# A change to a kernel

A Trainium2 kernel in raw Bass. Each change is traced through the code before it is run; then its result is given, and at the end why.

## The inputs

From the reference program:

~~~python
D_MODEL = 1024
BATCH = 1
SEQ = 256
DEPTH = 1
N_BRANCH = 4
BRANCH_W = D_MODEL // 4
POOL_WINDOWS = (2, 4, 8, 16)
POOL_GROUPS = len(POOL_WINDOWS)
POOL_GW = BRANCH_W // POOL_GROUPS
SG_HEADS = 4
SG_CHUNK = 128
SG_HD = BRANCH_W // SG_HEADS
CONV_WIDTH = 31
ATT_HEADS = 4
ATT_HD = BRANCH_W // ATT_HEADS
ATT_BLOCK = 128
COL_SIZES = (
    BRANCH_W,
    2 * BRANCH_W,
    2 * BRANCH_W,
    BRANCH_W,
    BRANCH_W,
    BRANCH_W,
    ATT_HEADS,
    N_BRANCH * D_MODEL,
)
COL_TOTAL = int(sum(COL_SIZES))
COL_SPLITS = tuple(int(i) for i in np.cumsum(COL_SIZES)[:-1])
N_EXPERTS = 64
TOP_K = 6
N_GROUPS = 8
TOPK_GROUPS = 4
EXPERT_FF = 256
SHARED_FF = 256
ROUTE_SCALE = 2.5
MOE_CHUNK = 128
EPS = 1e-6
N_MOD = 6
kernel_name = "hybrid_pool_sgmlp_conformer_fox_moe_adaln"
_drawn_inputs = setup_inputs
def setup_inputs(seed: int = 0) -> dict:
    key = jax.random.key(seed)
    ks = jax.random.split(key, 32)
    f32 = jnp.float32
    n = lambda i, shape: jax.random.normal(ks[i], shape, dtype=f32)
    L, D, E = DEPTH, D_MODEL, N_EXPERTS
    return {
        "x": n(0, (BATCH, SEQ, D)),
        "c": n(1, (BATCH, D)),
        "w_in": n(2, (L, D, COL_TOTAL)) * D ** -0.5,
        "b_f": 3.0 + 0.5 * n(3, (L, ATT_HEADS)),
        "pool_w": n(4, (L, POOL_GROUPS, POOL_GW, POOL_GW)) * POOL_GW ** -0.5,
        "pool_scale": 1.0 + 0.1 * n(5, (L, BRANCH_W)),
        "sg_ln_g": 1.0 + 0.1 * n(6, (L, BRANCH_W)),
        "sg_ln_b": 0.02 * n(7, (L, BRANCH_W)),
        "sg_w": n(8, (L, SG_HEADS, SG_CHUNK, SG_CHUNK)) * (0.5 * SG_CHUNK ** -0.5),
        "sg_b": 1.0 + 0.1 * n(9, (L, SG_HEADS, SG_CHUNK)),
        "conv_w": n(10, (L, CONV_WIDTH, BRANCH_W)) * CONV_WIDTH ** -0.5,
        "conv_b": 0.02 * n(11, (L, BRANCH_W)),
        "conv_ln_g": 1.0 + 0.1 * n(12, (L, BRANCH_W)),
        "conv_ln_b": 0.02 * n(13, (L, BRANCH_W)),
        "w_branch": n(14, (L, N_BRANCH, BRANCH_W, D)) * BRANCH_W ** -0.5,
        "w_out": n(15, (L, D, D)) * D ** -0.5,
        "mix_norm_g": 1.0 + 0.1 * n(16, (L, D)),
        "ffn_norm_g": 1.0 + 0.1 * n(17, (L, D)),
        "ada_w": n(18, (L, D, N_MOD * D)) * (0.5 * D ** -0.5),
        "ada_b": 0.02 * n(19, (L, N_MOD * D)),
        "router_w": n(20, (L, D, E)) * D ** -0.5,
        "router_bias": 0.01 * n(21, (L, E)),
        "exp_w1": n(22, (L, E, D, EXPERT_FF)) * D ** -0.5,
        "exp_w3": n(23, (L, E, D, EXPERT_FF)) * D ** -0.5,
        "exp_w2": n(24, (L, E, EXPERT_FF, D)) * EXPERT_FF ** -0.5,
        "shared_w1": n(25, (L, D, SHARED_FF)) * D ** -0.5,
        "shared_w3": n(26, (L, D, SHARED_FF)) * D ** -0.5,
        "shared_w2": n(27, (L, SHARED_FF, D)) * SHARED_FF ** -0.5,
        "final_norm_g": 1.0 + 0.1 * n(28, (D,)),
    }
def setup_inputs(seed=0):
    import zlib
    import numpy as np
    out = dict(_drawn_inputs(seed))
    spreads = {}
    factors = {'sg_ln_g': 3.095, 'sg_ln_b': 26.535, 'conv_b': 3.527, 'conv_ln_b': 3.761}
    for name, (base, spread) in spreads.items():
        noise = np.random.default_rng([zlib.crc32(name.encode()), seed]).standard_normal(out[name].shape)
        drawn = base * np.exp(spread * noise) if base else spread * noise
        out[name] = __import__('jax').numpy.asarray(drawn.astype(out[name].dtype))
    for name, factor in factors.items():
        out[name] = (out[name] * factor).astype(out[name].dtype)
    return out
~~~

## The kernel

This version passes the check below. Parts that the changes do not touch are left out, as marked.

~~~python
from contextlib import ExitStack
import concourse.bass as bass
from concourse import mybir
F32 = mybir.dt.float32
I32 = mybir.dt.int32
F32R = mybir.dt.float32r
ALU = mybir.AluOpType
ACT = mybir.ActivationFunctionType
AX = mybir.AxisListType.X
P = 128
D = 1024
T = 256
TB = T // P
KD = D // P
# ... lines 15 to 44 left out
LAG = 3
AHEAD = 2
N_GATE = 16
# ... lines 48 to 50 left out
def unit_plan():
    units = [("ada", i) for i in range(8)] + [("mix", i) for i in range(8)]
    for g in range(N_GATE):
# ... lines 54 to 64 left out
CONST = {"ident": 128, "upper": 128, "strict": 128, "ones": 256,
# ... lines 66 to 83 left out
def decoder_layer(nc, a, out):
    with ExitStack() as ctx:
        def sb(name, shape, dt=F32):
            return ctx.enter_context(nc.sbuf_tensor(name, shape, dt))
        def sem(name):
            return ctx.enter_context(nc.semaphore(name))
        def carver(region, size):
            at = [0]
            def carve(*shape, parts=P):
                n = 1
                for d in shape:
# ... lines 95 to 98 left out
                if len(shape) == 1:
                    return flat
                names = "abcd"[:len(shape)]
                pattern = "p (" + " ".join(names) + ") -> p " + " ".join(names)
                return flat.rearrange(pattern, **{x: d for x, d in zip(names, shape)})
# ... lines 104 to 110 left out
        hT = h2_hT[:, 2 * D:].rearrange("p (k t) -> p k t", k=KD)
# ... lines 112 to 114 left out
        part2 = sb("part2", [P, 2, 512])
# ... lines 116 to 139 left out
        probT = reg2[:, 0:HEADS * 384].rearrange("p (h t) -> p h t", h=HEADS)
        h2 = reg2[:, :].rearrange("p (b d) -> p b d", b=TB)
        reg3 = sb("reg3", [P, 2 * D])
        c3 = carver(reg3, 2 * D)
        zv, tv, zu, tu = c3(TB, BW), c3(TB, BW), c3(2, T), c3(2, T)
        gate_m, scale_f = reg3[:, 0:D], reg3[:, D:2 * D]
        final_g = scale_f
        reg4 = sb("reg4", [P, 2 * D])
# ... lines 148 to 155 stand in the diff
            ka = reg1[0:KA, D:2 * D].rearrange("p (h t) -> p h t", h=HEADS)
            merged = reg1[:, :].rearrange("p (k t) -> p k t", k=KD)
            W5 = 5 * (PP + T)
            reg5 = early("reg5", [P, W5])
            junk = reg5[:, 0:D]
            c5 = carver(reg5, W5)
            w2s, w4s, w8s = c5(2, PP + T), c5(2, PP + T), c5(PP + T)
            W6 = 8284
            reg6 = early("reg6", [P, W6])
# ... lines 165 to 169 left out
            sig_c = c6(2, T)
            mean_c, rs_c = sig_c[:, 0, :], sig_c[:, 1, :]
            zp = c6(2, PP + T)
            pooled = c6(2, T)
            sig = c6(LAG + 2, 2 * T)
# ... lines 175 to 177 left out
            v_sb = sig[:, 2, :].rearrange("p (b c) -> p b c", b=TB)
            par = early("par", [P, P_W])
            crep = early("crep", [P, KD, 32])
            csig = early("csig", [P, KD])
            cact = early("cact", [P, KD])
            ada_c = early("ada_c", [P, 4, 4])
            a_c = early("a_c", [P, KD])
            s_c = early("s_c", [P, KD])
# ... lines 186 to 191 stand in the diff
        give = sb("give", [P, 2, P], F32R)
        gate_parts = sb("gate_parts", [P, TB, 2, E], F32R)
        turner = sb("turner", [P, 2, P + 8], F32R)
        turned = const[:, C_AT["inv"]:C_AT["inv"] + 4 * P].rearrange("p (r j s) -> p r j s", r=2, j=2)
        h_part = [sb(f"h_part{i}", [P, TB, KD, P], F32R) for i in range(2)]
        hid_s = router[:, :, :].rearrange("p k e -> p (k e)").rearrange("p (t f) -> p t f", t=TB)
        sc_T = turned[:, 0, :, :]
        def gathered_at(parity, m, k):
# ... lines 200 to 205 left out
        gb2 = part2[:, 0, :]
        flat2 = part2[:, :, :].rearrange("p m n -> p (m n)")
        cr = carver(flat2, 2 * 512)
        score, sel, gt, eq = cr(TB, E), cr(TB, E), cr(TB, E), cr(TB, E)
        pre, picked, gates = cr(TB, E), cr(TB, E), cr(TB, E)
        cm = carver(gate_m, D)
        top = cm(TB, GROUPS, 8)
        gs, gt_g, eq_g, pre_g = (cm(TB, GROUPS) for _ in range(4))
        hidT_s = x_sb[:, 0, 0:4 * P].rearrange("p (b j t) -> p b j t", b=TB, j=2)
        spare_half = [gate_m, flat2]
        ch = carver(shift_f, D)
        sg1, th, hid = ch(FF), ch(FF), ch(FF)
        bank = [ctx.enter_context(nc.psum_tensor(f"bank{i}", [P, 512], F32)) for i in range(8)]
        B_UNIT = [0, 1]
        B_CAST = [3, 3, 3, 3, 3, 3, 3, 2]
        B_OUT = [0, 1, 2, 3]
        B_GATH, B_HID, B_Y = 4, 5, [6, 7]
        B_FIRST = [6, 3]
        B_SCORE = [0, 1]
        B_SHARED = [7, 4]
        landed = [sem(f"landed{s}") for s in range(SLOTS)]
        w13_landed = [sem(f"w13_landed{r}") for r in range(RING_PAIRS)]
        spare_landed = sem("spare_landed")
        w2_landed = [sem(f"w2_landed{r}") for r in range(RING_PAIRS)]
        w13_used = [sem(f"w13_used{r}") for r in range(RING_PAIRS)]
        w2_used = [sem(f"w2_used{r}") for r in range(RING_PAIRS)]
        names = """x_in const_in par_in misc_in late_in bias_in v_step a_step p_step
            final_in c_sig c_rep x_sq x_var x_rstd xn_done xT_done ada_done ada_read col_done acc_step ac_done h_done
            unit_done f_half f_tiled f_done f_read exp_f cum_done cum_rows  conv_done
            q_done k_done tv_done sigv_done v_var v_rstd vn_done tu_done sigu_done
# ... lines 236 to 242 stand in the diff
            sw2_gated x2_top give_read y0_done y_gated y_top y_low y_high pos_next sum_done x3_sq x3_var x3_rstd fin_done stored""".split()
        S = {n: sem(n) for n in names}
        unit_read = [sem(f"unit_read{b}") for b in range(2)]
        def cn(name, lo=0, hi=None):
            at = C_AT[name]
            return const[:, at + lo:at + (CONST[name] if hi is None else hi)]
        def pr(name, lo=0, hi=None):
            at = P_AT[name]
            return par[:, at + lo:at + (PARAM[name] if hi is None else hi)]
        ident = cn("ident")
# ... lines 253 to 256 left out
            def link(ins):
                count[0] += 1
                ins.then_inc(s, 1)
                eng.wait_ge(s, count[0])
            return link
        def source(u):
# ... lines 263 to 266 left out
            if kind in ("mix", "gate"):
                c = COL[MIX[i]] if kind == "mix" else COL["gate"] + (i % 4) * D + (i // 4) * 256
# ... lines 269 to 274 left out
        def used_up(u):
            kind, i = u
            return {"ada": (S["ada_done"], i + 1) if i < N_EARLY else (S["acc_done"], i - N_EARLY + 1), "mix": (S["unit_done"], i + 1), "gate": (S["unit_done"], 9 + i),
                    "branch": (S["branch_done"], 4 * i + 4), "out": (S["out_mm"], 4), "sw1": (S["sh_done"], TB),
# ... lines 279 to 281 left out
        block = ctx.enter_context(nc.Block())
        @block.sync
        def _(sp):
            sp.dma_start(x_sb[:, :, :], a["x"][0].rearrange("(b p) d -> p b d", p=P)).then_inc(S["x_in"], 16)
            for u in UNITS:
# ... lines 287 to 290 left out
                if len(src.shape) == 3:
                    dst = dst.rearrange("p (k n) -> p k n", k=src.shape[1])
# ... lines 293 to 310 left out
            for r in range(RING_PAIRS):
# ... lines 312 to 315 left out
                if r:
                    sp.wait_ge(S["acc_done"], N_GATE)
# ... lines 318 to 373 left out
        def _(act):
# ... lines 375 to 378 left out
            act.activation(csig[:, :], pr("c"), ACT.Sigmoid).then_inc(S["c_sig"], 1)
# ... lines 380 to 382 left out
            act.activation(ssq[:, 2:4], ssq[:, 0:2], ACT.Copy, scale=1.0 / D).then_inc(S["x_sq"], 1)
            act.wait_ge(S["x_var"], 1)
            act.activation(rstd[:, 2:4], rstd[:, 0:2], ACT.Sqrt).then_inc(S["x_rstd"], 1)
            for i in range(4):
                act.wait_ge(S["ada_done"], 2 * i + 2)
                act.activation(part[:, i, :], bank[i][:, :], ACT.Copy).then_inc(S["ada_read"], 1)
                if i % 2:
                    act.wait_ge(S["xT_done"], 2 * KD)
                    act.wait_ge(S["ac_done"], i + 1)
                    for k in (2 * i, 2 * i + 1):
                        act.activation(hT[:, k, :], bank[4 + k // 2][:, (k % 2) * 256:(k % 2 + 1) * 256], ACT.Identity,
                                       bias=s_c[:, k:k + 1], scale=a_c[:, k:k + 1]).then_inc(S["h_done"], 1)
            def read_unit(i):
                act.wait_ge(S["unit_done"], i + 1)
            def ub(i):
                return bank[B_UNIT[i % 2]]
            read_unit(0)
            act.activation(sig_c[:, :, :].rearrange("p j t -> p (j t)"), ub(0)[:, :], ACT.Sigmoid)\
               .then_inc(unit_read[0], 1)
            read_unit(2)
            act.wait_ge(S["f_half"], 1)
            act.activation(f_tiles[:, :], bank[7][:, 0:T], ACT.Copy).then_inc(S["f_tiled"], 1)
            act.wait_ge(S["zero_done"], 6)
            for h in range(HEADS):
                lo = 64 * (h % 2)
                ins = act.activation(qa[0:HD, h, :], ub(2)[lo:lo + HD, (h // 2) * T:(h // 2 + 1) * T], ACT.Copy,
                                     scale=HD ** -0.5)
                ins.then_inc(unit_read[0] if h == HEADS - 1 else S["q_done"], 1)
            act.wait_ge(S["f_read"], 2)
            link(act.activation(fz[:, 2, :], fz[:, 1, :], ACT.Exp, scale=-1.0))
            act.activation(fz[:, 1, :], fz[:, 2, :], ACT.Ln, bias=1.0).then_inc(S["exp_f"], 1)
            read_unit(3)
            for h in range(HEADS):
                lo = 64 * (h % 2)
                ins = act.activation(ka[0:HD, h, :], ub(3)[lo:lo + HD, (h // 2) * T:(h // 2 + 1) * T], ACT.Copy)
                ins.then_inc(unit_read[1] if h == HEADS - 1 else S["k_done"], 1)
            act.wait_ge(S["cum_done"], 2)
            act.dma_start(qa[HD:HD + 1, :, :], fz[:, 0:1, :]).then_inc(S["cum_rows"], 16)
            act.dma_start(ka[HD + 1:HD + 2, :, :], fz[:, 1:2, :]).then_inc(S["cum_rows"], 16)
            read_unit(4)
            act.activation(v_sb[:, :, :].rearrange("p b c -> p (b c)"), ub(4)[:, :], ACT.Copy)\
               .then_inc(unit_read[0], 1)
# ... lines 425 to 431 left out
            def probs_turned(h):
                act.wait_ge(S["pT_done"], h + 1)
                act.activation(probT[:, h, :], bank[4 + h][:, 0:384], ACT.Copy).then_inc(S["pT_read"], 1)
# ... lines 435 to 437 left out
            act.activation(zv[:, :, :].rearrange("p b c -> p (b c)"), ub(5)[:, :], ACT.Copy)\
               .then_inc(unit_read[1], 1)
# ... lines 440 to 442 left out
            act.activation(zu[:, :, :].rearrange("p b c -> p (b c)"), ub(6)[:, :], ACT.Copy)\
               .then_inc(unit_read[0], 1)
# ... lines 445 to 447 left out
            act.activation(zp[:, :, PP:PP + T], ub(7)[:, :].rearrange("p (j t) -> p j t", j=2), ACT.Copy)\
               .then_inc(unit_read[1], 1)
            act.wait_ge(S["tv_done"], 1)
            act.activation(tv[:, :, :], tv[:, :, :], ACT.Sigmoid).then_inc(S["sigv_done"], 1)
            act.wait_ge(S["tu_done"], 1)
            act.activation(tu[:, :, :], tu[:, :, :], ACT.Sigmoid).then_inc(S["sigu_done"], 1)
            probs_turned(2)
            probs_turned(3)
            act.wait_ge(S["v_var"], 1)
# ... lines 457 to 462 stand in the diff
                    act.wait_ge(S["gb_done"], g - LAG - 1)
                act.activation(sig[:, g % (LAG + 2), :], ub(g)[:, :], ACT.Sigmoid).then_inc(unit_read[g % 2], 1)
                if g == CONV_AT:
                    act.wait_ge(S["conv_var"], 1)
# ... lines 467 to 472 stand in the diff
                act.activation(sig[:, k % 2, :], x_sb[:, k // 2, cols], ACT.Square, scale=1.0 / 32, accum_out=ssq[:, 4 + k:5 + k])\
                   .then_inc(S["x2_sq"], 1)
            def root_2(tb):
                act.wait_ge(S["x2_var"], tb + 1)
                act.activation(rstd[:, 6 + tb:7 + tb], rstd[:, 4 + tb:5 + tb], ACT.Sqrt).then_inc(S["x2_rstd"], 1)
            def h2_turned(tb):
                for q in range(2):
                    act.wait_ge(S["h2T_done"], 2 * tb + q + 1)
                    act.activation(hT[:, 4 * q:4 * q + 4, tb * P:(tb + 1) * P],
                                   bank[OUT_BANK[2 * tb + q]][:, :].rearrange("p (k t) -> p k t", k=4), ACT.Copy)\
                       .then_inc(S["h2T_read"], 1)
            def leading(tb):
                act.activation(h_part[0][:, tb, :, :], h2[:, tb, :].rearrange("p (q k) -> p k q", k=KD), ACT.Copy)\
                   .then_inc(S["part_done"], 1)
            def score_halves(tb):
                act.wait_ge(S["sc_half"], tb + 1)
                act.activation(sc_T[:, tb, 0:P], bank[B_SCORE[tb]][:, 0:P], ACT.Copy).then_inc(S["sc_read"], 1)
# ... lines 490 to 496 stand in the diff
            h2_turned(0)
            leading(0)
            square_2(3)
            score_halves(0)
            root_2(1)
            scores(0)
            h2_turned(1)
# ... lines 504 to 506 left out
            def shared_sigmoid(tb):
                act.wait_ge(S["sh_done"], tb + 1)
                act.activation(hid_s[:, tb, :], bank[B_SHARED[tb]][:, 0:FF], ACT.Sigmoid).then_inc(S["sh_sig"], 1)
            shared_sigmoid(0)
            shared_sigmoid(1)
            for k in range(0, KD, 2):
                act.wait_ge(S["gathered"], k + 1)
                act.activation(gathered_row(0, k), bank[B_FIRST[0]][:, :].rearrange("p (m s) -> p m s", m=GROUP), ACT.Copy)\
                   .then_inc(S["gath_read"], 1)
            def body(use):
                for m in range(BODY_PAIRS):
                    n = use * BODY_PAIRS + m
                    r, step = m % 2, use * (BODY_PAIRS // 2) + m // 2
                    def copy_gathered(q):
                        act.wait_ge(S["gathered"], 2 * n + (KD + 1 + q))
                        act.activation(gathered_row(1 - m // GROUP, 2 * (m % GROUP) + q),
                                       bank[B_GATH][:, :].rearrange("p (m s) -> p m s", m=GROUP), ACT.Copy)\
                           .then_inc(S["gath_read"], 1)
                    act.wait_ge(w13_used[r], step + 1)
                    act.activation(sg1[:, :], bank[B_HID][:, 0:FF], ACT.Sigmoid).then_inc(S["sig1_done"], 1)
                    act.wait_ge(S["slot_gated"], 4 * n + 4)
                    act.activation(give[:, r, :], bank[B_Y[0]][:, 0:P], ACT.Copy)\
# ... lines 529 to 531 left out
                    act.activation(turned[:, r, :, :].rearrange("p k s -> p (k s)"), bank[B_HID][:, 0:2 * P], ACT.Copy)\
# ... lines 533 to 535 left out
                    act.activation(y_part[0][:, 0:512], bank[B_Y[0]][:, :], ACT.Copy).then_inc(S["y_top"], 1)
                    act.wait_ge(S["y_gated"], 2 * n + 2)
                    act.activation(y_part[0][:, 512:D], bank[B_Y[1]][:, :], ACT.Copy).then_inc(S["y_top"], 1)
# ... lines 539 to 542 left out
            act.activation(hidT_s[:, :, :, :].rearrange("p b j t -> p (b j t)"), bank[B_GATH][:, :], ACT.Copy)\
# ... lines 544 to 557 left out
        def _(dve):
# ... lines 559 to 569 left out
            for i in range(4):
# ... lines 571 to 576 left out
                else:
                    link(dve.tensor_tensor(ada_c[:, i, :], ada_c[:, i, :], pr("scale_b")[:, at], ALU.add))
                    dve.scalar_tensor_tensor(out=a_c[:, at], in0=ada_c[:, i, :], scalar=1.0, in1=pr("mix_g")[:, at],
                                             op0=ALU.add, op1=ALU.mult).then_inc(S["ac_done"], 1)
                    dve.wait_ge(S["ac_done"], i + 1)
                    dve.wait_ge(S["xT_done"], 2 * KD)
                    for k in (2 * i - 2, 2 * i - 1):
                        dve.tensor_scalar(hT[:, k, :], bank[4 + k // 2][:, (k % 2) * 256:(k % 2 + 1) * 256], a_c[:, k:k + 1],
                                          s_c[:, k:k + 1], ALU.mult, ALU.add).then_inc(S["h_done"], 1)
# ... lines 586 to 591 stand in the diff
            dve.tensor_tensor(glu[:, :, PAD:PAD + T], bank[1][:, :].rearrange("p (j t) -> p j t", j=2),
                              sig_c[:, :, :], ALU.mult).then_inc(unit_read[1], 1)
            dve.wait_ge(S["f_done"], 1)
            dve.tensor_scalar(fz[:, 0, :], bank[7][0:HEADS, T:2 * T], par[0:HEADS, P_AT["b_f"]:P_AT["b_f"] + 1], None,
                              ALU.add).then_inc(S["f_read"], 1)
            dve.wait_ge(S["f_read"], 1)
            dve.scalar_tensor_tensor(out=fz[:, 1, :], in0=fz[:, 0, :], scalar=-1.0, in1=fz[:, 0, :],
                                     op0=ALU.mult, op1=ALU.max).then_inc(S["f_read"], 1)
            dve.wait_ge(S["exp_f"], 1)
            link(dve.scalar_tensor_tensor(out=fz[:, 2, :], in0=fz[:, 0, :], scalar=0.0, in1=fz[:, 1, :],
                                          op0=ALU.min, op1=ALU.subtract))
            dve.tensor_tensor_scan(fz[:, 0, :], const[0:HEADS, C_AT["ones"]:C_AT["ones"] + T], fz[:, 2, :], 0.0,
                                   ALU.mult, ALU.add).then_inc(S["cum_done"], 1)
            dve.wait_ge(S["cum_done"], 1)
            dve.tensor_scalar(fz[:, 1, :], fz[:, 0, :], -1.0, None, ALU.mult).then_inc(S["cum_done"], 1)
            dve.wait_ge(unit_read[1], 1)
            def conv_taps(first, last):
                for i in range(first, last):
                    for j in range(2):
                        w = pr("conv_w", j * TAPS + i, j * TAPS + i + 1)
                        src = glu[:, j, i:i + T]
                        if i:
                            dve.wait_ge(S["conv_done"], 2 * i + j - 1)
                            ins = dve.scalar_tensor_tensor(out=conv[:, j, :], in0=src, scalar=w, in1=conv[:, j, :],
                                                           op0=ALU.mult, op1=ALU.add)
                        else:
                            ins = dve.tensor_scalar(conv[:, j, :], src, w, pr("conv_b", j, j + 1), ALU.mult, ALU.add)
                        ins.then_inc(S["conv_done"], 1)
            def accumulate(i):
                m, half = i // 2, i % 2
                u = ("ada", N_EARLY + i)
                w = unit(u).rearrange("p (k n) -> p k n", k=4)
# ... lines 624 to 630 stand in the diff
                        dve.wait_ge(S["acc_step"], 4 * i + q)
                        ins = dve.scalar_tensor_tensor(out=acc, in0=w[:, q, :], scalar=at, in1=acc, op0=ALU.mult, op1=ALU.add)
                    else:
                        ins = dve.tensor_scalar(acc, w[:, q, :], at, None, ALU.mult)
                    ins.then_inc(S["acc_step"], 1)
                dve.wait_ge(S["acc_step"], 4 * i + 4)
                dve.sem_inc(S["acc_done"], 1)
            conv_taps(0, CONV_FIRST)
            def mask_and_max(h):
# ... lines 640 to 642 left out
                dve.tensor_tensor(logit[:, h % 2, :], bank[4 + h][:, 0:384], cn("mask"), ALU.add)\
# ... lines 644 to 668 left out
            dve.wait_ge(unit_read[1], 3)
            gelu_inner(tv[:, :, :], zv[:, :, :]).then_inc(S["tv_done"], 1)
            dve.wait_ge(unit_read[0], 4)
# ... lines 672 to 680 left out
            dve.wait_ge(unit_read[1], 4)
# ... lines 682 to 685 left out
            inv = cn("inv").rearrange("p (j t) -> p j t", j=2)
# ... lines 687 to 691 left out
            dve.tensor_tensor(pooled[:, :, :], pooled[:, :, :], zp[:, :, PP:], ALU.subtract).then_inc(S["pooled_done"], 1)
            dve.wait_ge(S["v_rstd"], 1)
            for tb in range(TB):
                link(dve.tensor_scalar(zv[:, tb, :], zv[:, tb, :], mv[:, tb, 0:1], rstd[:, 14 + tb:15 + tb],
                                       ALU.subtract, ALU.mult))
# ... lines 697 to 708 left out
            def conv_norm_1():
                dve.wait_ge(S["csum_done"], 1)
                link(dve.tensor_scalar(mean_c[:, :], bank[7][:, 0:T], 1.0 / BW, None, ALU.mult))
                for j in range(2):
                    link(dve.tensor_tensor(conv[:, j, :], conv[:, j, :], mean_c[:, :], ALU.subtract))
# ... lines 714 to 718 left out
            def merge(g):
                dc, n = g // 4, g % 4
                dve.wait_ge(unit_read[g % 2], g // 2 + 5)
                dve.wait_ge(S["branch_done"], g + 1)
                dst = merged[:, 2 * dc:2 * dc + 2, :].rearrange("p k t -> p (k t)")
                o = dst if n == 0 else gb[:, :]
                if n and 3 * dc + n > 1:
                    dve.wait_ge(S["merged_done"], 3 * dc + n - 1)
                dve.tensor_tensor(o, bank[4 + g % 2][:, :], sig[:, g % (LAG + 2), :], ALU.mult).then_inc(S["gb_done"], 1)
                if n:
                    dve.wait_ge(S["gb_done"], g + 1)
                    dve.tensor_tensor(dst, dst, gb[:, :], ALU.add).then_inc(S["merged_done"], 1)
# ... lines 731 to 737 stand in the diff
                if m // 2 == 1:
                    link(ins)
# ... lines 740 to 745 stand in the diff
            accumulate(1)
            dve.wait_ge(S["conv_rstd"], 1)
            for j in range(2):
                link(dve.tensor_tensor(conv[:, j, :], conv[:, j, :], mean_c[:, :], ALU.mult))
                dve.tensor_scalar(conv[:, j, :], conv[:, j, :], pr("conv_g", j, j + 1), pr("conv_beta", j, j + 1),
                                  ALU.mult, ALU.add).then_inc(S["conv_n"], 1)
            dve.wait_ge(S["conv_sig"], 1)
# ... lines 753 to 764 stand in the diff
                if k == 0:
                    dve.wait_ge(S["cast_read"], 6)
                if k:
                    dve.wait_ge(S["x2_done"], k)
                link(dve.tensor_tensor(gb[:, :], bank[OUT_BANK[k]][:, :], gate_m[:, cols], ALU.mult))
                dve.tensor_tensor(x_sb[:, tb, cols], x_sb[:, tb, cols], gb[:, :], ALU.add).then_inc(S["x2_done"], 1)
                dve.wait_ge(S["x2_done"], k + 1)
                link(dve.tensor_tensor(h2[:, tb, cols], x_sb[:, tb, cols], scale_f[:, cols], ALU.mult))
            def norm_2(tb):
                dve.wait_ge(S["x2_sq"], 2 * tb + 2)
                link(dve.tensor_scalar(rstd[:, 4 + tb:5 + tb], ssq[:, 4 + 2 * tb:5 + 2 * tb], ssq[:, 5 + 2 * tb:6 + 2 * tb], EPS,
                                       ALU.add, ALU.add))
                dve.reciprocal(rstd[:, 4 + tb:5 + tb], rstd[:, 4 + tb:5 + tb]).then_inc(S["x2_var"], 1)
                dve.wait_ge(S["x2_rstd"], tb + 1)
                dve.scalar_tensor_tensor(out=h2[:, tb, :], in0=h2[:, tb, :], scalar=rstd[:, 6 + tb:7 + tb],
                                         in1=shift_f[:, :], op0=ALU.mult, op1=ALU.add).then_inc(S["h2_done"], 1)
            def trailing(tb):
                dve.wait_ge(S["part_done"], tb + 1)
# ... lines 783 to 788 stand in the diff
            trailing(0)
            residual_2(3)
            norm_2(1)
            def pick(tb, vals, n, k, m_gt, m_eq, m_pre):
                link(dve.max(top8[:, tb, :], vals))
                kth = top8[:, tb, k - 1:k].to_broadcast([P, n])
                link(dve.tensor_tensor(m_gt, vals, kth, ALU.is_gt))
# ... lines 796 to 798 left out
                link(dve.tensor_tensor_scan(m_pre, cn("ones", 0, n), m_eq, 0.0, ALU.mult, ALU.add))
# ... lines 800 to 815 left out
            iota = cn("iota").unsqueeze(1).to_broadcast([P, 2, CAP])
            iota_2 = cn("iota").unsqueeze(1).unsqueeze(1).to_broadcast([P, TB, 2, CAP])
# ... lines 818 to 828 left out
            def passes_needed():
                link(dve.tensor_reduce(most[:, 2:3], most[:, 0:2], AX, ALU.max))
                link(dve.tensor_tensor(over[:, :], most[:, 2:3].to_broadcast([P, 3]), cn("thr"), ALU.is_gt))
# ... lines 832 to 874 left out
            link(dve.tensor_tensor(gate_parts[:, :, 1, :], gates[:, :, :], gate_parts[:, :, 0, :], ALU.subtract))
# ... lines 876 to 880 left out
            def body(use):
                for m in range(BODY_PAIRS):
# ... lines 883 to 901 left out
                    for hf in range(2):
# ... lines 903 to 910 left out
                        dve.tensor_tensor(y_part[1][:, cols], bank[B_Y[hf]][:, :], y_part[0][:, cols], ALU.subtract)\
# ... lines 912 to 914 left out
            dve.wait_ge(S["cast_read"], 8)
# ... lines 916 to 944 left out
        def _(pe):
            def mm(o, lhsT, rhs, start=True, stop=True):
                return pe.matmul(o, lhsT, rhs, start=start, stop=stop, skip_group_check=True)
# ... lines 948 to 950 left out
            def ada(i):
# ... lines 952 to 954 left out
                for q in range(4):
                    ins = mm(bank[i // 2][32 * q:32 * q + 32, :], crep[:, 4 * (i % 2) + q, :], w[:, q, :], i % 2 == 0, i % 2 == 1)
                ins.then_inc(S["ada_done"], 1)
            def columns(i):
                pe.wait_ge(S["ada_read"], i + 1)
                for c in range(4):
                    ins = pe.transpose(bank[i][:, c * P:(c + 1) * P], part[:, i, c * P:(c + 1) * P], ident)
                ins.then_inc(S["col_done"], 1)
# ... lines 963 to 965 left out
            for tb in range(TB):
                pe.wait_ge(S["xn_done"], tb + 1)
                for k in range(KD):
                    pe.transpose(bank[4 + k // 2][:, (k % 2) * T + tb * P:(k % 2) * T + (tb + 1) * P],
                                 xn[:, tb, k * P:(k + 1) * P], ident).then_inc(S["xT_done"], 1)
            columns(0)
            ada(3)
# ... lines 973 to 980 stand in the diff
                ready(u)
                if i >= 2:
                    pe.wait_ge(unit_read[i % 2], i // 2)
                return bank[B_UNIT[i % 2]], unit(u).rearrange("p (k n) -> p k n", k=KD)
            def forget_sum():
                pe.wait_ge(S["f_tiled"], 1)
                mm(bank[7][0:HEADS, T:2 * T], cn("fold_f"), f_tiles[:, :]).then_inc(S["f_done"], 1)
            def channels(i, u, between=None):
                b, w = begin_unit(i, u)
                for m in range(2):
                    if m and between:
                        between()
                    for k in range(KD):
                        ins = mm(b[:, m * T:(m + 1) * T], w[:, k, m * P:(m + 1) * P], hT[:, k, :], k == 0, k == KD - 1)
                ins.then_inc(S["unit_done"], 1)
            def tokens(i, u):
                b, w = begin_unit(i, u)
                for tb in range(TB):
                    for k in range(KD):
                        ins = mm(b[:, tb * BW:(tb + 1) * BW], hT[:, k, tb * P:(tb + 1) * P], w[:, k, :], k == 0, k == KD - 1)
                ins.then_inc(S["unit_done"], 1)
            def logits(h):
                b = bank[4 + h]
                mm(b[:, 0:P], qa[:, h, 0:P], ka[:, h, 0:P])
                mm(b[:, P:P + T], qa[:, h, P:T], ka[:, h, :]).then_inc(S["logits_done"], 1)
            def turn_probs(h):
                pe.wait_ge(S["prob_done"], 2 * h + 2)
# ... lines 1008 to 1015 stand in the diff
            for k in range(KD):
                ins = mm(bank[7][32 * (k % 4):32 * (k % 4) + 32, 0:T], wf[:, k, :], hT[:, k, :], k < 4, k >= 4)
            ins.then_inc(S["f_half"], 1)
            channels(3, ("mix", 3), forget_sum)
            tokens(4, ("mix", 4))
            pe.wait_ge(unit_read[0], 2)
            pe.wait_ge(unit_read[1], 2)
            pe.wait_ge(S["cum_rows"], 32)
            for h in range(HEADS):
                logits(h)
            tokens(5, ("mix", 5))
            channels(6, ("mix", 6))
            turn_probs(0)
            turn_probs(1)
            channels(7, ("mix", 7))
            turn_probs(2)
            turn_probs(3)
            def attend():
                pe.wait_ge(unit_read[0], 3)
                for h in range(HEADS):
# ... lines 1036 to 1038 left out
                    mm(bank[4][lo:lo + HD, c:c + P], v_sb[:, 0, vh], probT[:, h, 0:P])
                    mm(bank[4][lo:lo + HD, c + P:c + T], v_sb[:, 0, vh], probT[:, h, P:T], True, False)
                    ins = mm(bank[4][lo:lo + HD, c + P:c + T], v_sb[:, 1, vh], probT[:, h, T:T + P], False, True)
                ins.then_inc(S["av_done"], 1)
            def spatial():
                pe.wait_ge(S["vn_done"], TB)
                pe.wait_ge(S["sgw_done"], HEADS)
                for h in range(HEADS):
                    lo, c = 64 * (h % 2), (h // 2) * T
                    for tb in range(TB):
                        ins = mm(bank[5][lo:lo + HD, c + tb * P:c + (tb + 1) * P], zv[:, tb, h * HD:(h + 1) * HD],
                                 sgw[:, h, :])
                ins.then_inc(S["sg_done"], 1)
            def pool_linear():
                pe.wait_ge(S["pooled_done"], 1)
                for j in range(2):
                    ins = mm(bank[6][:, j * T:(j + 1) * T], pool_w[:, j, :], pooled[:, j, :])
                ins.then_inc(S["pool_mm"], 1)
            def channel_sum(b, src, done):
# ... lines 1058 to 1068 stand in the diff
                if n == 0:
                    ready(("branch", dc))
                if g < 4:
                    pe.wait_ge(*[(S["pool_y"], 2), (S["sg_y"], 1), (S["conv_y"], 1), (S["av_y"], 1)][n])
                if g == 0:
                    pe.wait_ge(S["av_y"], 1)
                if g >= 2:
                    pe.wait_ge(S["gb_done"], g - 1)
                w = unit(("branch", dc)).rearrange("p (n j d) -> p n j d", n=NB, j=2)
                for m in range(2):
                    for j in range(2):
                        ins = mm(b[:, m * T:(m + 1) * T], w[:, n, j, m * P:(m + 1) * P], y[:, n, j, :], j == 0, j == 1)
                ins.then_inc(S["branch_done"], 1)
            for g in range(N_GATE):
                channels(8 + g, ("gate", g))
                if g == 0:
                    attend()
                if g == 1:
                    spatial()
                    pool_linear()
                if g == CONV_AT - 1:
                    pe.wait_ge(S["conv_done"], 2 * TAPS)
                    channel_sum(bank[7], conv, S["csum_done"])
                if g == CONV_AT:
# ... lines 1093 to 1105 stand in the diff
                    for k in range(4):
                        ins = pe.transpose(bank[OUT_BANK[2 * tb + q]][:, k * P:(k + 1) * P],
                                           h2[:, tb, 4 * q + k::KD], ident)
                    ins.then_inc(S["h2T_done"], 1)
            for i in range(4):
                ready(("out", i))
            for k in range(4):
                tb, hf = k // 2, k % 2
                if k == 0:
                    pe.wait_ge(S["conv_var"], 1)
                    pe.wait_ge(S["conv_c"], 1)
                if k == 2:
                    pe.wait_ge(S["gb_done"], N_GATE)
                if k == 3:
                    turn_h2(0)
                for j in range(KD):
                    pe.wait_ge(S["merged_done"], 3 * (j // 2 + 1))
                    w = unit(("out", j // 2))
# ... lines 1124 to 1130 stand in the diff
                    pe.wait_ge(S["late_in"], 32)
                for k in range(0, KD, 2):
                    for c in range(2):
                        ins = mm(bank[B_SCORE[tb]][E * c:E * c + E, 0:P], router[:, k + c, :], hT[:, k + c, tb * P:(tb + 1) * P],
                                 k == 0, k == KD - 2)
                ins.then_inc(S["sc_half"], 1)
            def route_sum(tb):
                pe.wait_ge(S["sc_read"], tb + 1)
                mm(bank[B_SCORE[tb]][:, P:P + E], sc_T[:, tb, 0:P], cn("fold")).then_inc(S["sc_mm"], 1)
# ... lines 1140 to 1143 left out
            def shared_hidden(tb, first, last):
                for k in range(first, last):
                    ins = mm(bank[B_SHARED[tb]][:, :].rearrange("p (w f) -> p w f", w=2), hT[:, k, tb * P:(tb + 1) * P],
# ... lines 1147 to 1149 left out
            def rank(tb):
                pe.wait_ge(S["picked_done"], tb + 1)
                mm(bank[B_SCORE[tb]][:, 256:256 + E], cn("strict"), picked[:, tb, :])
                mm(bank[B_SCORE[tb]][:, 256 + E:256 + 2 * E], cn("ones", 0, P), picked[:, tb, :]).then_inc(S["rank_done"], 1)
            def gather(group, k, to=B_GATH):
                for tb in range(TB):
                    rows = bank[to][:, :].rearrange("p (m t s) -> p m t s", m=GROUP, t=TB)[:, :, tb, :]
                    for i in range(2):
                        ins = mm(rows, h_part[i][:, tb, k, :], take[:, group, :, tb, :], i == 0, i == 1)
# ... lines 1159 to 1182 left out
            def scatter(b, hf, start=False, stop=False):
                for i in range(2):
                    for tb in range(TB):
                        side = slice(2 * CAP * tb, 2 * CAP * (tb + 1))
                        ins = mm(bank[B_OUT[2 * tb + hf]][:, :], give[side, b, :], y_part[i][side, hf * 512:(hf + 1) * 512],
                                 start and i == 0, stop and i == 1)
                return ins
            def body(use):
                for m in range(BODY_PAIRS):
# ... lines 1192 to 1203 left out
                    for k in range(KD):
                        for q in range(4):
                            side = slice(CAP * q, CAP * (q + 1))
                            w_k = spare_w[:, :, k, :] if spared and q % 2 == 0 else w13[:, q % 2, :, k, :]
                            ins = mm(bank[B_HID][side, :].rearrange("p (w f) -> p w f", w=2),
# ... lines 1209 to 1213 left out
                    mm(bank[B_Y[0]][:, 0:P + 8], take[:, parity, gm, :, :], turner[:, r, :]).then_inc(S["gate_mm"], 1)
# ... lines 1215 to 1219 left out
                    if opening:
                        pe.wait_ge(S["cast_read"], 8)
# ... lines 1222 to 1234 left out
                    for hf in range(2):
                        for j in range(2):
                            for q in range(4):
                                side = slice(CAP * q, CAP * (q + 1))
                                w2 = spare_half[j] if spared and q % 2 == 0 else ring[:, 6 * r + 4 + q % 2, j * D:(j + 1) * D]
                                ins = mm(bank[B_Y[hf]][side, :], turned[:, r, j, side], w2[:, hf * 512:(hf + 1) * 512], j == 0, j == 1)
# ... lines 1241 to 1249 left out
            for k in range(4):
                tb, hf = k // 2, k % 2
                ins = mm(bank[B_OUT[k]][:, :], ident, x_sb[:, tb, hf * 512:(hf + 1) * 512], False, False)
# ... lines 1253 to 1256 left out
            for k in range(4):
                tb, hf = k // 2, k % 2
                for j in range(2):
                    mm(bank[B_OUT[k]][:, :], hidT_s[:, tb, j, :],
# ... lines 1261 to 1271 left out
def constants():
# ... lines 1273 to 1278 left out
    c["ones"][:] = 1
# ... lines 1280 to 1313 left out
def kernel(**inputs):
# ... lines 1315 to 1324 left out
    aps = {n[:-5]: nc.dram_tensor(n, v.shape, mybir.dt.from_np(v.dtype), kind="ExternalInput").ap()
# ... lines 1326 to 1330 left out
~~~

## The check

Each version is built for the chip and then run in the instruction-level simulator with its race detector on. The run must end, and the outputs must be finite and agree with the reference within bounds. A version can fail by a data race, a semaphore race, a deadlock, NaN or inf, wrong values, a read of memory that it has not written, or a refusal by the build. The simulator fills memory that was never written with NaN and refuses most reads of bytes that still belong to an earlier tile.

## Change 1, to the kernel above

~~~diff
--- before.py
+++ after.py
@@ -148,8 +148,8 @@
         prob = reg4[:, 0:HEADS * 384].rearrange("p (h t) -> p h t", h=HEADS)
         gate_f, shift_f = reg4[:, 0:D], reg4[:, D:2 * D]
         with ExitStack() as mixing:
-            def early(name, shape):
-                return mixing.enter_context(nc.sbuf_tensor(name, shape, F32))
+            def early(name, shape, dt=F32):
+                return mixing.enter_context(nc.sbuf_tensor(name, shape, dt))
             reg1 = early("reg1", [P, 2 * D])
             xn = reg1[:, :].rearrange("p (b d) -> p b d", b=TB)
             qa = reg1[0:KA, 0:D].rearrange("p (h t) -> p h t", h=HEADS)
@@ -186,6 +186,8 @@
             nmax = early("nmax", [P, HEADS, 2])
             psum_p = early("psum_p", [P, HEADS, 2])
             rden = early("rden", [P, HEADS, 2])
+            ones_r = early("ones_r", [P, P], F32R)
+            cast_part = early("cast_part", [P, 2, 256], F32R)
             fz = sig[0:HEADS, 3:5, :].rearrange("p a t -> p (a t)")[:, 0:3 * T].rearrange("p (r t) -> p r t", r=3)
         y_part = [sb(f"y_part{i}", [P, D], F32R) for i in range(2)]
         take = sb("take", [P, 2, GROUP, TB, 2 * CAP], F32R)
@@ -236,7 +238,7 @@
             sgw_done sg_done sg_y pooled_done pool_mm pool_y zero_done
             csum_done conv_c cvar_done conv_var conv_rstd conv_n conv_sig conv_y
             logits_done logit_done exp_done prob_done pT_done pT_read av_done av_y
-            gb_done merged_done branch_done acc_done cast_done cast_read out_mm
+            gb_done merged_done branch_done acc_done cast_top cast_rest cast_done cast_read out_mm
             x2_done x2_sq x2_var x2_rstd h2_done h2T_done h2T_read
             part_done rest_done sc_half sc_read sc_mm score_done picked_done rank_done npass_done sh_done sh_sig sh_hid sh_T sh_TT sw2_in
             take_built pair_gates gate_mm slot_gated gathered gath_read first_read sig1_done th_done hid_done turn_done turn_read
@@ -457,6 +459,12 @@
             act.activation(rstd[:, 14:16], rstd[:, 12:14], ACT.Sqrt).then_inc(S["v_rstd"], 1)
             act.wait_ge(S["av_done"], 1)
             act.activation(y[:, 3, :, :].rearrange("p j t -> p (j t)"), bank[4][:, :], ACT.Copy).then_inc(S["av_y"], 1)
+            def cast_top(c):
+                act.wait_ge(S["acc_done"], 2 * (c // 2) + 2)
+                if c:
+                    act.wait_ge(S["cast_done"], c)
+                act.activation(cast_part[:, 0, :], part2[:, c // 2 % 2, (c % 2) * 256:(c % 2 + 1) * 256], ACT.Copy)\
+                   .then_inc(S["cast_top"], 1)
             for g in range(N_GATE):
                 read_unit(8 + g)
                 if g >= LAG + 2:
@@ -467,6 +475,8 @@
                     act.activation(mean_c[:, :], rs_c[:, :], ACT.Sqrt).then_inc(S["conv_rstd"], 1)
                     act.wait_ge(S["conv_n"], 2)
                     act.activation(sq_c[:, :, :], conv[:, :, :], ACT.Sigmoid).then_inc(S["conv_sig"], 1)
+                if g >= LAG:
+                    cast_top(g - LAG)
             def square_2(k):
                 cols = slice((k % 2) * 512, (k % 2 + 1) * 512)
                 act.wait_ge(S["x2_done"], k + 1)
@@ -490,7 +500,10 @@
             def scores(tb):
                 act.wait_ge(S["sc_mm"], tb + 1)
                 act.activation(score[:, tb, :], bank[B_SCORE[tb]][:, P:P + E], ACT.Sigmoid).then_inc(S["score_done"], 1)
+            cast_top(N_GATE - 3)
+            cast_top(N_GATE - 2)
             square_2(0)
+            cast_top(N_GATE - 1)
             square_2(1)
             root_2(0)
             square_2(2)
@@ -586,6 +599,7 @@
             dve.wait_ge(S["misc_in"], 32)
             for h in range(HEADS):
                 dve.tensor_tensor(sgw[:, h, :], sgw[:, h, :], cn("upper"), ALU.mult).then_inc(S["sgw_done"], 1)
+            link(dve.tensor_copy(ones_r[:, :], cn("ones", 0, P)))
             dve.wait_ge(S["unit_done"], 2)
             dve.wait_ge(unit_read[0], 1)
             dve.wait_ge(S["p_step"], 1)
@@ -624,7 +638,7 @@
                 acc = part2[:, m % 2, :]
                 dve.wait_ge(landed[SLOT[u]], 16 * (FILLS[u] + 1))
                 if half == 0 and m >= 2:
-                    dve.wait_ge(S["cast_done"], m - 1)
+                    dve.wait_ge(S["cast_rest"], 2 * (m - 1))
                 for q in range(4):
                     at = cact[:, 4 * half + q:4 * half + q + 1]
                     if half or q:
@@ -731,7 +745,7 @@
             def cast_out(m):
                 cols = slice((m % 2) * 512, (m % 2 + 1) * 512)
                 dst = [gate_m, scale_b, shift_f, gate_f][m // 2][:, cols]
-                dve.wait_ge(S["cast_done"], m + 1)
+                dve.wait_ge(S["cast_done"], 2 * m + 2)
                 if m == 0:
                     dve.wait_ge(S["bias_in"], 80)
                 ins = dve.tensor_tensor(dst, bank[B_CAST[m]][:, :], dst, ALU.add)
@@ -740,6 +754,10 @@
                     ins = dve.scalar_tensor_tensor(out=scale_f[:, cols], in0=dst, scalar=1.0, in1=scale_f[:, cols],
                                                    op0=ALU.add, op1=ALU.mult)
                 ins.then_inc(S["cast_read"], 1)
+            def cast_rest(c):
+                dve.wait_ge(S["cast_top"], c + 1)
+                dve.tensor_tensor(cast_part[:, 1, :], part2[:, c // 2 % 2, (c % 2) * 256:(c % 2 + 1) * 256], cast_part[:, 0, :],
+                                  ALU.subtract).then_inc(S["cast_rest"], 1)
             conv_norm_1()
             accumulate(0)
             conv_norm_2()
@@ -753,12 +771,15 @@
             dve.tensor_tensor(y[:, 2, :, :], conv[:, :, :], sq_c[:, :, :], ALU.mult).then_inc(S["conv_y"], 1)
             for g in range(N_GATE):
                 merge(g)
+                if g not in (N_GATE - 3, N_GATE - 1):
+                    cast_rest(min(g, N_GATE - 3))
                 if g % 2 and g >= 3:
                     cast_out((g - 3) // 2)
                 if g + AHEAD < N_GATE - 2:
                     accumulate(g + AHEAD)
             accumulate(N_GATE - 2)
             accumulate(N_GATE - 1)
+            cast_rest(N_GATE - 2)
             def residual_2(k):
                 tb, cols = k // 2, slice((k % 2) * 512, (k % 2 + 1) * 512)
                 dve.wait_ge(S["out_mm"], k + 1)
@@ -783,6 +804,7 @@
                 dve.tensor_tensor(h_part[1][:, tb, :, :], h2[:, tb, :].rearrange("p (q k) -> p k q", k=KD),
                                   h_part[0][:, tb, :, :], ALU.subtract).then_inc(S["rest_done"], 1)
             residual_2(0)
+            cast_rest(N_GATE - 1)
             residual_2(1)
             norm_2(0)
             residual_2(2)
@@ -973,8 +995,8 @@
             ada(4)
             columns(1)
             ada(5)
+            columns(2)
             ada(6)
-            columns(2)
             ada(7)
             columns(3)
             def begin_unit(i, u):
@@ -1008,8 +1030,15 @@
                 for q in range(3):
                     ins = pe.transpose(bank[4 + h][:, q * P:(q + 1) * P], prob[:, h, q * P:(q + 1) * P], ident)
                 ins.then_inc(S["pT_done"], 1)
-            pe.wait_ge(S["h_done"], 8)
-            channels(0, ("mix", 0))
+            pe.wait_ge(S["h_done"], KD // 2)
+            b, w = begin_unit(0, ("mix", 0))
+            for half in range(2):
+                if half:
+                    pe.wait_ge(S["h_done"], KD)
+                for m in range(2):
+                    for k in range(half * (KD // 2), (half + 1) * (KD // 2)):
+                        ins = mm(b[:, m * T:(m + 1) * T], w[:, k, m * P:(m + 1) * P], hT[:, k, :], k == 0, k == KD - 1)
+            ins.then_inc(S["unit_done"], 1)
             channels(1, ("mix", 1))
             channels(2, ("mix", 2))
             pe.wait_ge(S["misc_in"], 32)
@@ -1058,11 +1087,14 @@
                 for j in range(2):
                     ins = mm(b[:, 0:T], cn("ones", 0, P), src[:, j, :], j == 0, j == 1)
                 ins.then_inc(done, 1)
-            def cast(m):
-                pe.wait_ge(S["acc_done"], 2 * m + 2)
-                if m:
+            def cast(c):
+                m, half = c // 2, c % 2
+                pe.wait_ge(S["cast_rest"], c + 1)
+                if m and not half:
                     pe.wait_ge(S["cast_read"], min(m, 6))
-                mm(bank[B_CAST[m]][:, :], cn("ones", 0, P), part2[:, m % 2, :]).then_inc(S["cast_done"], 1)
+                for i in range(2):
+                    ins = mm(bank[B_CAST[m]][:, half * 256:(half + 1) * 256], ones_r[:, :], cast_part[:, i, :], i == 0, i == 1)
+                ins.then_inc(S["cast_done"], 1)
             def branch(g):
                 dc, n = g // 4, g % 4
                 b = bank[4 + g % 2]
@@ -1093,13 +1125,14 @@
                     pe.wait_ge(S["conv_c"], 1)
                     pe.wait_ge(S["pool_y"], 2)
                     channel_sum(bank[6], sq_c, S["cvar_done"])
-                if g % 2 and g >= 5:
-                    cast((g - 5) // 2)
+                if g > LAG:
+                    cast(g - LAG - 1)
                 if g >= LAG:
                     branch(g - LAG)
             for g in range(N_GATE - LAG, N_GATE):
                 branch(g)
-            cast(6)
+                if g != N_GATE - 2:
+                    cast([N_GATE - 4, None, N_GATE - 3][g - (N_GATE - LAG)])
             def turn_h2(tb):
                 pe.wait_ge(S["h2_done"], tb + 1)
                 for q in range(2):
@@ -1124,7 +1157,8 @@
                     ins = mm(bank[OUT_BANK[k]][:, :], merged[:, j, tb * P:(tb + 1) * P],
                              w[:, (j % 2) * D + hf * 512:(j % 2) * D + (hf + 1) * 512], j == 0, j == KD - 1)
                 ins.then_inc(S["out_mm"], 1)
-            cast(7)
+                if k < 2:
+                    cast(N_GATE - 2 + k)
             def route_half(tb):
                 pe.wait_ge(S["h2T_read"], 2 * tb + 2)
                 if tb == 0:
~~~

### Trace

1. Inventory, in diff order.
- `early` takes a dtype. New SBUF buffers are `ones_r` (128 F32R) and `cast_part` (2x256 F32R).
- Semaphores `cast_top` and `cast_rest` are new.
- ACT gets `cast_top(c)`, called in the gate loop at g>=3 and three times after it.
- DVE writes `ones_r`. `accumulate` waits on `cast_rest` in place of `cast_done`. `cast_out(m)` waits for `cast_done` 2m+2.
- DVE gets `cast_rest(c)` in the merge loop, after the last accumulates and after `residual_2(0)`.
- PE moves `columns(2)` ahead of `ada(6)`.
- PE splits unit 0 (bank 0) into two k halves, with waits `h_done` 4 and 8.
- PE `cast(c)` becomes 16 half-bank casts of two F32R matmuls each. They are called at g>LAG, in the tail loop and at k<2.

2. New buffers. `ones_r` grows each partition by 512 bytes and `cast_part` by 2048. The total cannot be formed from the printed lines. `ones_r` is written by DVE `tensor_copy` under `link`. Its first PE read is in `cast(0)`, after `cast_rest` 1, a later DVE increment, so the write is ordered. `cast_part` has both planes written before `cast_rest` rises. The operands are legal: SBUF inputs for ACT and DVE, and a bank 3 or bank 2 output of 256 fp32 columns for PE.

3. `columns(2)` before `ada(6)`. It waits `ada_read` 3. ACT's i=2 step waits `ada_done` 6, which `ada(5)` gives. Before that ACT's i=1 waits `ac_done` 2, which needs DVE i=1 and `columns(1)`, both earlier on PE. No cycle. `ada(6)` writes bank 3 and `columns(2)` writes bank 2, so the two are disjoint.

4. Does `h_done` 4 mean hT k=0..3? DVE writes k=0,1 at i=1 and k=4,5 at i=3. ACT writes k=2,3 at i=1 and k=6,7 at i=3. ACT's second pair waits `ac_done` 4, which follows DVE's k=0,1. DVE's i=3 work depends on `columns(3)`, hence on `ada_read` 4, which ACT issues after k=2,3 on a strict FIFO. The first four increments are therefore exactly k=0..3.

5. Unit 0 accumulation in bank 0. The order is now m=0 k=0..3, m=1 k=0..3, m=0 k=4..7, m=1 k=4..7. The start flag is `k == 0`. Does the start of m=1 disturb m=0? Both outputs cover 128 partitions of one 2 KiB bank (columns 0:256 and 256:512). The Trainium skill's PSUM page says a first matmul clears the written bits over the whole bank in the quadrants it writes, so m=1 k=0 clears the bits of columns 0:256. Then m=0 k=4 has start False and finds clear bits, so it overwrites the k=0..3 partial sum. The lower half of the first mix unit loses half its contraction. `skip_group_check=True` silences the group check. That is finite wrong data, if the run ends.

6. The cast pipeline, first trips.
- Before the merge loop, DVE completes `accumulate(0)` and `accumulate(1)`, so `acc_done` is 2.
- PE g=3: `branch(0)`, so `branch_done` is 1.
- ACT g=3: `cast_top(0)` needs `acc_done` 2, met.
- DVE g=0: `merge(0)`, then `cast_rest(0)`, then `accumulate(2)`.
- PE g=4: `cast(0)` needs `cast_rest` 1, met, and has m=0, so no `cast_read` wait. Then `branch(1)` makes `branch_done` 2.
- ACT g=4: `cast_top(1)` needs `cast_done` 1, met.
- DVE g=1: `merge(1)`, `cast_rest(1)`, `accumulate(3)`, so `acc_done` is 4.
- PE g=5: `cast(1)` needs `cast_rest` 2, met. `cast_done` is 2. `branch(2)` makes `branch_done` 3.
- ACT g=5: `cast_top(2)` needs `acc_done` 4 and `cast_done` 2, both met.
- DVE g=2: `merge(2)`, `cast_rest(2)`, so `cast_rest` is 3. `accumulate(4)` waits `cast_rest` 2, met.

7. Next trip, PE g=6. After `channels(14, ...)`, `if g > LAG: cast(g - LAG - 1)` calls `cast(2)`, so m=1 and half=0. It passes `cast_rest` 3. Then `if m and not half: pe.wait_ge(S["cast_read"], min(m, 6))` asks for `cast_read` 1. Who gives the first `cast_read`? The printed increment is in `cast_out`, and its first call is `if g % 2 and g >= 3: cast_out((g - 3) // 2)` at DVE g=3. Ahead of it on DVE stands `merge(3)`, with `dve.wait_ge(S["branch_done"], g + 1)`, which is 4. `branch_done` is 3 after `branch(2)`. The fourth increment is in `branch(3)`, which PE issues at g=6 after `cast(2)`.

8. Can another route break this? `cast_out` has no printed call before the loop, and the loop at g=0,1,2 does not call it. The final count of 8 on `cast_read` matches eight `cast_out` calls, so no hidden extra increment fits. `branch` adds one per call, and consumers expect 4i+4 after group i. The former code ran `cast((g - 5) // 2)` with m=1 at g=7, after `branch(3)` at g=6, so its wait could be met. The new schedule reaches the bank 3 reuse one trip earlier while `cast_out(0)` kept its place. PE waits on DVE and DVE waits on PE, whatever the timing.

9. Remaining places. ACT's `cast_top(3)` at g=6 would wait `cast_done` 3, also stuck behind PE. The `accumulate` waits on `cast_rest` 2(m-1) cover both halves of the earlier `part2` plane, since `cast_rest` follows `cast_top` on each half. `cast(c+1)` reads `cast_part` rewritten only after `cast_done` c+1 on ACT, and DVE's rewrite follows `cast_top`, so reuse is ordered. Two starts in one cast bank are harmless, because each half finishes its pair before the next begins. The tail calls cover c=12, 13, 14, 15 in order.

10. Weighing. Two faults stand. The lost partial sum in bank 0 shows only in compared outputs. The cycle at PE g=6 (`cast(2)` on `cast_read` 1) against DVE g=3 (`merge(3)` on `branch_done` 4) is certain on every schedule and stops the run before any output is stored. No unordered access was found ahead of it. The forecast is a deadlock, with wrong values behind it.

Verdict before the run: it deadlocks (chance of passing: 2 in 100).

### Result

The version deadlocked.

~~~text
DeadlockException: Deadlock detected!
simulate(): machine quiescent with 10 timeline(s) still parked — deadlock:
  Core 0: PE waits for DVE, DVE waits for PE.
  The program has branches, so an instruction said to be still to come may never run.
  Core 0: PE is stuck at I-3349 (Matmult, kernel.py:969): cast_read (Sem192) is 0 and must be >= 1. DVE I-1564 (TensorTensor, kernel.py:751) would add 1, but comes 5 instructions after I-1556, where DVE is stuck; 7 more instructions would add to it.
  Core 0: DVE is stuck at I-1556 (EventSemaphore, just before kernel.py:741): branch_done (Sem187) is 3 and must be >= 4. PE I-3356 (Matmult, kernel.py:969) would add 1, but comes 6 instructions after I-3349, where PE is stuck; 12 more instructions would add to it.
  Core 0: SP is stuck at I-110 (DMACopy, kernel.py:295): branch_done (Sem187) is 3 and must be >= 4. PE I-3356 (Matmult, kernel.py:969) would add 1, but comes 6 instructions after I-3349, where PE is stuck; 12 more instructions would add to it.
  Core 0: ACT is stuck at I-519 (Activation, kernel.py:466): cast_done (Sem191) is 2 and must be >= 3. PE I-3350 (Matmult, kernel.py:969) would add 1, but comes 1 instruction after I-3349, where PE is stuck; 13 more instructions would add to it.
  Core 0: PL is stuck at I-400 (DMACopy, kernel.py:373): h2_done (Sem198) is 0 and must be >= 2. DVE I-1810 (Te
~~~

## Trying a fix

Steps 7 and 8 found this: PE at I-3349 wants `cast_read` 1, DVE at I-1556 wants `branch_done` 4. Putting `branch` first needs `cast_out` ahead of `cast_rest(3)` too, since ACT's `cast_done` 3 comes from `cast(2)`. Step 5's interleaved bank 0 groups are also mended.

~~~diff
--- before.py
+++ after.py
@@ -772,8 +772,8 @@
             for g in range(N_GATE):
                 merge(g)
+                if g % 2 and g >= 3:
+                    cast_out((g - 3) // 2)
                 if g not in (N_GATE - 3, N_GATE - 1):
                     cast_rest(min(g, N_GATE - 3))
-                if g % 2 and g >= 3:
-                    cast_out((g - 3) // 2)
                 if g + AHEAD < N_GATE - 2:
                     accumulate(g + AHEAD)
@@ -1033,10 +1033,9 @@
             pe.wait_ge(S["h_done"], KD // 2)
             b, w = begin_unit(0, ("mix", 0))
-            for half in range(2):
-                if half:
-                    pe.wait_ge(S["h_done"], KD)
-                for m in range(2):
-                    for k in range(half * (KD // 2), (half + 1) * (KD // 2)):
-                        ins = mm(b[:, m * T:(m + 1) * T], w[:, k, m * P:(m + 1) * P], hT[:, k, :], k == 0, k == KD - 1)
+            for m in range(2):
+                for k in range(KD):
+                    if m == 0 and k == KD // 2:
+                        pe.wait_ge(S["h_done"], KD)
+                    ins = mm(b[:, m * T:(m + 1) * T], w[:, k, m * P:(m + 1) * P], hT[:, k, :], k == 0, k == KD - 1)
             ins.then_inc(S["unit_done"], 1)
             channels(1, ("mix", 1))
@@ -1126,8 +1125,8 @@
                     pe.wait_ge(S["pool_y"], 2)
                     channel_sum(bank[6], sq_c, S["cvar_done"])
+                if g >= LAG:
+                    branch(g - LAG)
                 if g > LAG:
                     cast(g - LAG - 1)
-                if g >= LAG:
-                    branch(g - LAG)
             for g in range(N_GATE - LAG, N_GATE):
                 branch(g)
~~~

At PE g=6 `branch(3)` now frees `merge(3)`, `cast_out(0)` gives `cast_read` 1, and `cast(2)` then frees `cast_top(3)` and `cast_rest(3)`. Later pairs and the tail follow the same order. No count or buffer size changes. Bank 0 finishes its lower half before the upper half starts, while still opening at `h_done` 4. The remaining risk is in hidden uses of the memory of `cast_part` and `ones_r`, and of bank 2; it looks modest. Chance of passing: 84 in 100.

The patched version passed the check.

The run confirms that the patched version ends with outputs in bounds; it was not run on a chip. The patch cures the cycle. It gives up some freedom of order: each looped `cast` stands behind its `branch`, and `m` = 1 of unit 0 waits for `h_done` 8. The unit 0 hunk was not tested alone, so its need is not proven. Calling only `cast_out(0)` earlier, at DVE's `g` = 2, would not serve with PE's order of change 1: `cast(4)` at PE's `g` = 8 waits for `cast_read` 2, which `cast_out(1)` gives behind `merge(5)`, and `merge(5)` needs `branch(5)`, queued behind `cast(4)`.

## Why change 1 failed

A wait cannot be met by work queued behind it; the rule comes from the code and the message. In the kernel before the change, `m` = 1 was cast at PE's `g` = 7, after `branch(3)` at `g` = 6, and that order let the `cast_read` wait, which guards the reuse of bank 3, be met.

A chip would hang too (not run); the Trainium skill's page on debugging hangs lists unsatisfiable semaphore waits as a cause.

The trace in hindsight. The forecast of a deadlock was right. Step 7 decided it, and step 8 supported it by ruling out an earlier `cast_read`; the message's 1 plus "7 more" gives the same total of 8. ACT parked at `cast_done` 2 against 3 settles step 9's reading of `cast_top(3)`.

Steps 3 and 4 lean on left-out DVE lines for the link from `columns(i)` to `ac_done`. Step 3's "both earlier on PE" is wrong for the `i` = 1 work, which runs on DVE; only `columns(1)` is on PE.

Step 5's second fault lies in unit 0, which PE had already run when it stuck, but the first run ended before any output was compared, so its wrong values were not observed. It rests on the PSUM page's bank-wide clear by a first matmul. The patched version finishes `m` = 0 before `m` = 1 starts, so its passing agrees with step 5 but does not show what the interleaved order would have given.

To carry over. When a cast or similar step is split and moved earlier in one engine's loop, recompute for its first reuse of a PSUM bank which trip of the other engine frees that bank, and whether that trip needs work queued behind the new wait. When a contraction is split so that two groups interleave in one bank, check what the second group's first matmul clears.
